# Gated block of pooling, memory attention, stick-breaking attention and feed-forward

A Trainium2 kernel in Tile, and a series of changes to it. Each change is traced through the code, then its result is given.

The kernel normalizes `x`, runs a pooling branch, an attention over a memory and a stick-breaking attention, gates the three branches, merges them and ends with a feed-forward part. Most fp32 matrix products are made from three matmuls over high and low `F32R` parts (`mm3`), and `pairs` computes a two-by-two block product with seven block products over the operands `A["11"]` to `A["S4"]`, all but `A["21"]`. TensorE writes eight PSUM banks shared out over the pools `pa`, `pz`, `pt` and `pv`. ScalarE and VectorE split and evacuate, and DMAs on the sync and GpSimd queues move weights and the intermediate DRAM tiles such as `gated`. The scheduler derives waits from the accesses of each tile. The order of first writes in the code decides who gets the next free slot of a tag.

## The inputs

The reference program's inputs, by name, type and shape:

~~~text
x: float32 [1, 1024, 1024]
mem: float32 [1, 256, 1024]
norm_mix_pre: float32 [1, 1024]
w_in: float32 [1, 1024, 5376]
w_pool_mix: float32 [1, 4, 128, 128]
pool_scale: float32 [1, 512]
w_pool_o: float32 [1, 512, 1024]
w_sb_o: float32 [1, 512, 1024]
norm_mem: float32 [1, 1024]
w_mem_kv: float32 [1, 1024, 512]
w_x_o: float32 [1, 256, 1024]
w_out: float32 [1, 1024, 1024]
norm_mix_post: float32 [1, 1024]
norm_ffn_pre: float32 [1, 1024]
w_ffn_in: float32 [1, 1024, 5632]
w_ffn_out: float32 [1, 2816, 1024]
norm_ffn_post: float32 [1, 1024]
~~~

## The kernel

This version passes the check below. Parts that the changes do not touch are left out, as marked.

~~~python
from contextlib import ExitStack
import concourse.bass as bass
import concourse.tile as tile
from concourse import mybir
from concourse.masks import make_identity
from concourse._compat import with_exitstack
F32 = mybir.dt.float32
F32R = mybir.dt.float32r
AF = mybir.ActivationFunctionType
ALU = mybir.AluOpType
PSUM = bass.MemoryType.PSUM
P = 128
D = 1024
KT = D // P
S = 1024
C = 512
NC = S // C
MEM = 256
NH = 8
HD = 64
XH = 4
DFF = 2816
NFF = DFF // P
EPS = 1e-6
SCALE = 0.125
LEAD = 8
HOLD = 3
EARLY = 3
PAIRED = 6
FILL_FIRST = 4
FILL_LAST = 8
TB = C // P
G_PRE, G_MEM, G_FPRE, G_POOL = 0, 8, 16, 24
@with_exitstack
def hybrid_block(
    ctx: ExitStack,
    tc: tile.TileContext,
    x: bass.AP,
# ... lines 39 to 47 left out
    w_xq: bass.AP,
    w_gate: bass.AP,
    w_mix: bass.AP,
    w_pool_o: bass.AP,
# ... lines 52 to 59 left out
):
    nc = tc.nc
    const = ctx.enter_context(tc.tile_pool(name="const", bufs=1))
    act = ctx.enter_context(tc.tile_pool(name="act", bufs=32))
    wpool = ctx.enter_context(tc.tile_pool(name="w", bufs=6))
    ap_ = ctx.enter_context(tc.tile_pool(name="a", bufs=16))
    b1p = ctx.enter_context(tc.tile_pool(name="b1", bufs=8))
    b2p = ctx.enter_context(tc.tile_pool(name="b2", bufs=8))
    cp = ctx.enter_context(tc.tile_pool(name="c", bufs=12))
    dp = ctx.enter_context(tc.tile_pool(name="d", bufs=6))
    rp = ctx.enter_context(tc.tile_pool(name="r", bufs=4))
    small = ctx.enter_context(tc.tile_pool(name="small", bufs=3))
    dram = ctx.enter_context(tc.tile_pool(name="dram", bufs=1, space=bass.MemoryType.DRAM))
    pa = ctx.enter_context(tc.tile_pool(name="pa", bufs=3, space=PSUM))
    pz = ctx.enter_context(tc.tile_pool(name="pz", bufs=2, space=PSUM))
    pt = ctx.enter_context(tc.tile_pool(name="pt", bufs=2, space=PSUM))
    pv = ctx.enter_context(tc.tile_pool(name="pv", bufs=1, space=PSUM))
    def t_act():
        return act.tile([P, C], F32R, tag="act", name="act")
    def t_a(dt=F32):
        return ap_.tile([P, C], dt, tag="a", name="a")
    def t_b1(dt=F32):
        return b1p.tile([P, C], dt, tag="b1", name="b1")
    def t_b2(dt=F32):
        return b2p.tile([P, C], dt, tag="b2", name="b2")
    def t_c(dt=F32):
        return cp.tile([P, C + 16], dt, tag="c", name="c")
    def t_d(dt=F32):
        return dp.tile([P, C + 16], dt, tag="d", name="d")
    def t_g():
        return small.tile([P, C], F32, tag="g", name="g", bufs=2)
    def t_r(dt=F32):
        return rp.tile([P, C + 16], dt, tag="r", name="r")
    def load(dst, src, queue=nc.sync):
        if dst.dtype == F32R and queue is not nc.gpsimd:
            dst, src = dst.bitcast(F32), src.bitcast(F32)
        tc.keep_in_program_order(queue.dma_start(dst, src))
    def ps_a():
        return pa.tile([P, C], F32, tag="pa", name="pa")
    def ps_z():
        return pz.tile([P, C], F32, tag="pz", name="pz")
    def ps_t():
        return pt.tile([P, C], F32, tag="pt", name="pt")
    def ps_v():
        return pv.tile([P, C], F32, tag="pv", name="pv")
    g_sb = const.tile([P, 28], F32, name="g_sb")
    nc.gpsimd.dma_start(g_sb, gains)
    ident = const.tile([P, P], F32, name="ident")
    make_identity(nc, ident)
    ones = const.tile([P, P], F32, name="ones")
    nc.vector.memset(ones, 1.0)
    mhalf = const.tile([P, 4], F32, name="mhalf")
    nc.vector.memset(mhalf, -0.5)
    zero = const.tile([P, 1], F32, name="zero")
    nc.vector.memset(zero, 0.0)
    warm = const.tile([P, 1], F32, name="warm")
# ... lines 116 to 119 left out
    rcnt = const.tile([P, 16], F32, name="rcnt")
    for k in range(16):
        nc.gpsimd.memset(rcnt[:, k : k + 1], 1.0 / (16 - k))
    def gain(base, k):
        return g_sb[:, base + k : base + k + 1]
    def split(src, n=C, lo=nc.vector, into=None):
        ws = wpool.tile([P, C], F32, tag="ws", name="ws", bufs=3)
        load(ws[:, :n], src)
        if into is None:
            wh = wpool.tile([P, C], F32R, tag="wh", name="wh", bufs=5)
            wl = wpool.tile([P, C], F32R, tag="wl", name="wl", bufs=5)
        else:
            wh, wl = into(), into()
        with tc.high_priority():
            nc.scalar.copy(wh[:, :n], ws[:, :n])
            lo.tensor_sub(wl[:, :n], ws[:, :n], wh[:, :n].bitcast(F32))
        return wh, wl
    def mm3(ps, lh, ll, rh, rl, first, last, onto=False):
        nc.tensor.matmul(ps, lh, rh, start=first, stop=False, skip_group_check=onto)
        nc.tensor.matmul(ps, lh, rl, start=False, stop=False, skip_group_check=onto)
        nc.tensor.matmul(ps, ll, rh, start=False, stop=last, skip_group_check=onto)
    def split_ps(hi, lo, ps):
        nc.scalar.copy(hi, ps)
        nc.vector.tensor_sub(lo, ps, hi.bitcast(F32))
    def inv_root(v, n):
        r = small.tile([P, 4], F32, tag="rc", name="rc")
        nc.gpsimd.tensor_tensor(r[:, :n], v[:, :n], mhalf[:, :n], ALU.pow)
        return r
    def rms_rows(ssum, width, pc, dst):
        nb = width // P
        for b in range(nb):
            nc.tensor.matmul(
                pc[:, b : b + 1], ssum[:, b * P : (b + 1) * P], ones[:, 0:1], start=True, stop=True
            )
        v = small.tile([P, 4], F32, tag="rv", name="rv")
        nc.vector.tensor_scalar(v[:, :nb], pc[:, :nb], 1.0 / D, EPS, ALU.mult, ALU.add)
        r = inv_root(v, nb)
        diag = t_r()
        for b in range(nb):
            nc.vector.tensor_scalar(
                diag[:, b * P : (b + 1) * P], ident, r[:, b : b + 1], None, ALU.mult
            )
        pb = ps_t()
        nc.tensor.matmul(pb[:, :width], ones, diag[:, :width], start=True, stop=True)
        nc.scalar.copy(dst[:, :width], pb[:, :width])
        return r
    xgh = [[t_a(F32R) for _ in range(NC)] for _ in range(KT)]
    xgl = [[None] * NC for _ in range(KT)]
    ssum = [t_r()[:, :C] for _ in range(NC)]
    pp = [[ps_a(), ps_a()], [ps_a(), ps_z()], [ps_z(), ps_v()], [None, None]]
    w_units = [None] * KT
    def pool_step(k):
        wh, wl = w_units[k]
        for g in range(3):
            for c in range(NC):
                gs = slice(g * P, (g + 1) * P)
                mm3(pp[g][c], wh[:, gs], wl[:, gs], xgh[k][c], xgl[k][c], k == 0, k == KT - 1)
    for k in range(KT):
        for c in range(NC):
            xr = t_d()[:, :C]
            load(xr, x[k, c])
            if c == 0:
                w_units[k] = split(w_pool[k], 3 * P)
            nc.scalar.activation(xgh[k][c], xr, AF.Copy, scale=gain(G_PRE, k))
            xgl[k][c] = (t_b1 if k < 4 else t_b2)(F32R)
            nc.vector.scalar_tensor_tensor(
                xgl[k][c], xr, gain(G_PRE, k), xgh[k][c].bitcast(F32), ALU.mult, ALU.subtract
            )
            if k == 0:
                nc.scalar.activation(ssum[c], xr, AF.Square)
            else:
                sq = t_c()[:, :C]
                nc.scalar.activation(sq, xr, AF.Square)
                nc.vector.tensor_add(ssum[c], ssum[c], sq)
        if k > 3:
            pool_step(k - 4)
    HK = KT // 2
    A = {n: [None] * HK for n in ("11", "12", "21", "22", "S1", "S2", "S3", "S4")}
    def parts(src, hi, lo, eng=nc.vector):
        nc.scalar.copy(hi, src)
        eng.tensor_sub(lo, src, hi.bitcast(F32))
        return hi, lo
    def normed_x(k, c, t):
        load(t, x[k, c])
        nc.vector.scalar_tensor_tensor(t, t, gain(G_PRE, k), rbc[c], ALU.mult, ALU.mult)
        return t
    msum = t_c()
    mr = [t_c()[:, :C] for _ in range(4)]
    for q in range(4):
        load(mr[q].rearrange("p (k m) -> p k m", k=2), mem[:, 2 * q : 2 * q + 2, :])
    mnh, mnl = [], []
    for q in range(4):
        h, l = t_act(), t_act()
        for i in range(2):
            k, s = 2 * q + i, slice(i * MEM, (i + 1) * MEM)
            nc.scalar.activation(h[:, s], mr[q][:, s], AF.Copy, scale=gain(G_MEM, k))
            nc.vector.scalar_tensor_tensor(
                l[:, s], mr[q][:, s], gain(G_MEM, k), h[:, s].bitcast(F32),
                ALU.mult, ALU.subtract,
            )
            mnh.append(h[:, s])
            mnl.append(l[:, s])
    units = [split(w_pool_l[half]) for half in range(2)]
    pc = ps_t()
    rbc = []
    a11 = []
    for c in range(NC):
        rb = t_r()[:, :C]
        rms_rows(ssum[c], C, pc[:, c * TB : (c + 1) * TB], rb)
        rbc.append(rb)
        pool_step(4 + c)
        if c == 1:
            first_mk = [split(w_mk[0, half]) for half in range(2)]
            first_gate = [t_g(), t_g()]
            for half in range(2):
                load(first_gate[half], w_gate[KT, half])
        else:
            for q in range(HK):
                a11.append(normed_x(q, 0, t_c()[:, :C]))
                A["11"][q] = parts(a11[q], t_act(), t_act())
    for q in range(4):
        sq = t_c()[:, :C]
        nc.scalar.activation(sq, mr[q], AF.Square)
        if q == 0:
            msq = sq
        else:
            nc.vector.tensor_add(msq, msq, sq)
    nc.vector.tensor_add(msum[:, :MEM], msq[:, :MEM], msq[:, MEM:])
    for k in range(6, KT):
        pool_step(k)
    for q in range(HK):
        u = normed_x(q + HK, 0, t_d()[:, :C])
        A["12"][q] = parts(u, t_act(), t_act())
    raw_d = [
        [dram.tile([P, C], F32, name=f"raw{g}{c}") for c in range(NC)] for g in range(4)
    ]
    pp[3] = [ps_a(), ps_a()]
    def keep_raw(g, c):
        t = t_c()[:, :C]
        nc.scalar.copy(t, pp[g][c])
        nc.gpsimd.dma_start(raw_d[g][c], t)
    for g in range(3):
        for c in range(NC):
            keep_raw(g, c)
    for c in range(NC):
# ... lines 265 to 267 left out
        keep_raw(3, c)
    rmb = t_c()
    rm = rms_rows(msum, MEM, pc[:, NC * TB :], rmb)
    def project(src, m, cs=range(NC), lo=nc.vector, ps=ps_a):
        accs = {c: ps() for c in cs}
        for half in range(2):
            wh, wl = split(src[m, half], lo=lo)
            for c in cs:
                for q in range(4):
                    k, qs = half * 4 + q, slice(q * P, (q + 1) * P)
                    ah, al = A[("1", "2")[c] + ("1", "2")[half]][q]
                    mm3(accs[c], wh[:, qs], wl[:, qs], ah, al, k == 0, k == KT - 1)
        return accs
    def stack_k(ps, n, hi, lo):
        nc.scalar.copy(hi[0][:HD, :n], ps[:HD, :n])
        nc.scalar.copy(hi[1][HD:, :n], ps[HD:, :n])
        nc.vector.tensor_sub(lo[0][:HD, :n], ps[:HD, :n], hi[0][:HD, :n].bitcast(F32))
        nc.vector.tensor_sub(lo[1][HD:, :n], ps[HD:, :n], hi[1][HD:, :n].bitcast(F32))
        for t in (hi, lo):
            nc.gpsimd.dma_start(t[0][HD:, :n], t[0][:HD, :n])
            nc.gpsimd.dma_start(t[1][:HD, :n], t[1][HD:, :n])
    def split_v(ps, n_heads, dst, scale=None):
        v = dst.rearrange("p (a b d) -> p a b d", b=4, d=HD)[:, : n_heads // 2]
        pv_ = ps[:, : n_heads * HD].rearrange("p (a b d) -> p a b d", b=2, d=HD)
        if scale is None:
            nc.scalar.copy(v[:, :, 0:4:3, :], pv_)
            nc.vector.tensor_sub(v[:, :, 1:3, :], pv_, v[:, :, 0:4:3, :].bitcast(F32))
            return
        nc.scalar.activation(v[:, :, 0:4:3, :], pv_, AF.Copy, scale=scale)
        for a in range(n_heads // 2):
            nc.vector.scalar_tensor_tensor(
                v[:, a, 1:3, :], pv_[:, a], scale, v[:, a, 0:4:3, :].bitcast(F32),
                ALU.mult, ALU.subtract,
            )
    def add_halves(ps, n, e, dst):
        own, other = (slice(0, HD), slice(HD, P)) if e == 0 else (slice(HD, P), slice(0, HD))
        t = small.tile([P, MEM], F32, tag="t", name="t", bufs=2)
        nc.scalar.copy(t[own, :n], ps[other, :n])
        nc.vector.tensor_add(dst[own], ps[own, :n], t[own, :n])
    mkh = [t_c(F32R)[:, :C] for _ in range(2)]
    mkl = [t_c(F32R)[:, :C] for _ in range(2)]
    for p in range(2):
        pk = ps_a()
        for half in range(2):
            wh, wl = first_mk[half] if p == 0 else split(w_mk[p, half])
# ... lines 313 to 317 left out
        mk = small.tile([P, MEM], F32, tag="t", name="t", bufs=2)
        nc.vector.tensor_mul(mk, pk[:, :MEM], rmb[:, :MEM])
        stack_k(mk, MEM, hi, lo)
    mv = [t_c(F32R)[:, :C] for _ in range(2)]
    pmv = [ps_a(), ps_a()]
    for q in range(4):
        wh, wl = split(w_mv[q])
# ... lines 325 to 334 left out
    def w_parts(u, lo=nc.vector):
        wh = wpool.tile([P, C], F32R, tag="wh", name="wh", bufs=5)
        wl = wpool.tile([P, C], F32R, tag="wl", name="wl", bufs=5)
        return parts(u, wh, wl, lo)
    def product(ps, w, a, first=False):
        wh, wl = w
        for q in range(HK):
            qs = slice(q * P, (q + 1) * P)
            ah, al = A[a][q]
            mm3(ps, wh[:, qs], wl[:, qs], ah, al, first and q == 0, q == HK - 1, not first)
    def copied(ps):
        t = t_c()[:, :C]
        nc.scalar.copy(t, ps)
        return t
    def aside():
        if background:
            background.pop(0)()
    background = []
    def quarters(src, m):
        raw = [[None, None], [None, None]]
        for h, i in ((0, 0), (1, 0), (0, 1), (1, 1)):
            raw[h][i] = t_b2()
            load(raw[h][i], src[m + i, h])
        return raw
    def opening(raw, sink, other=ps_a):
        (b11, b12), (b21, b22) = raw
        X, Y = ps_a(), other()
        product(X, w_parts(b11), "11", True)
        p1 = copied(X)
        product(Y, w_parts(b21), "12", True)
        nc.vector.tensor_add(p1, Y, p1)
        sink(0, 0, p1)
        return X
    def pairs(jobs, raws=None):
        raws = raws or [jobs[0][0]()]
        ahead = len(raws)
        opened = [opening(raws[j], jobs[j][1], (ps_a, ps_z)[j]) for j in range(ahead)]
        for j, (_, sink) in enumerate(jobs):
            (b11, b12), (b21, b22) = raws[j]
            if len(raws) == j + 1 < len(jobs):
                raws.append(jobs[j + 1][0]())
            X, Y = opened[j], ps_a()
            t = b11
            nc.vector.tensor_sub(t, b12, t)
            product(Y, w_parts(t), "S1", True)
            s5 = copied(Y)
            aside()
            nc.vector.tensor_sub(t, b22, t)
            product(X, w_parts(t), "S2")
            s2 = copied(X)
            product(Y, w_parts(b22), "S4")
            nc.vector.tensor_add(s2, Y, s2)
            sink(0, 1, s2)
            aside()
            nc.vector.tensor_sub(b12, b22, b12)
            product(X, w_parts(b12), "S3")
            nc.vector.tensor_add(s5, X, s5)
            sink(1, 1, s5)
            nc.vector.tensor_sub(b21, b21, t)
            if len(opened) == j + 1 < len(jobs):
                opened.append(opening(raws[j + 1], jobs[j + 1][1]))
            product(X, w_parts(b21), "22")
            sink(1, 0, X)
            aside()
    gated = [
        [[dram.tile([P, C], F32, name=f"gt{b}{m}{c}") for c in range(NC)] for m in range(KT)]
        for b in range(3)
    ]
    def to_gate(b, m):
        def sink(c, i, t):
            u = t_g() if c == 1 and i == 0 else t
            nc.scalar.activation(u, t, AF.Sigmoid)
            nc.gpsimd.dma_start(gated[b][m + i][c], u)
        return sink
    gate_accs = {}
    def gate_step(t, half, c, w):
        wh, wl = w
        if half == 0:
            gate_accs[t, c] = ps_a()
        for q in range(HK):
            qs = slice(q * P, (q + 1) * P)
            ah, al = A[("1", "2")[c] + ("1", "2")[half]][q]
            mm3(
                gate_accs[t, c], wh[:, qs], wl[:, qs], ah, al,
                half == 0 and q == 0, half == 1 and q == HK - 1,
            )
        if half == 1:
            gt = t_g()
            nc.scalar.activation(gt, gate_accs.pop((t, c)), AF.Sigmoid)
            nc.gpsimd.dma_start(gated[t // KT][t % KT][c], gt)
    def early(m):
        for half in range(2):
            w = w_parts(first_gate[half]) if m == 0 else split(w_gate[KT + m, half])
            gate_step(KT + m, half, 0, w)
    early(0)
    sums, a22 = [None] * HK, [None] * HK
    for q in range(HK):
        room = t_d if q < 3 else t_r
        sums[q], a22[q] = normed_x(q, 1, room()[:, :C]), normed_x(q + HK, 1, room()[:, :C])
        nc.vector.tensor_add(sums[q], sums[q], a22[q])
        A["S1"][q] = parts(sums[q], t_act(), t_act())
    xq_raws = [quarters(w_xq, 0)]
    early(1)
    xq_raws.append(quarters(w_q, 0))
    early(2)
    for q in range(HK):
        nc.vector.tensor_sub(sums[q], sums[q], a11[q])
        A["S2"][q] = parts(sums[q], t_a(F32R), t_a(F32R))
    for q in range(HK):
        u = t_c()[:, :C]
        nc.vector.tensor_sub(u, A["12"][q][0].bitcast(F32), sums[q])
        nc.vector.tensor_add(u, A["12"][q][1].bitcast(F32), u)
        A["S4"][q] = parts(u, t_a(F32R), t_a(F32R))
    for q in range(HK):
        nc.vector.tensor_sub(sums[q], a22[q], sums[q])
        A["S3"][q] = parts(sums[q], t_b1(F32R), t_b1(F32R))
    for q in range(HK):
        A["22"][q] = parts(a22[q], t_act(), t_act())
    def part_tiles(name, n):
        return [
            [[dram.tile([P, C], F32R, name=f"{name}{p}{c}{i}") for i in range(2)] for c in range(NC)]
            for p in range(n)
        ]
    xq_d, q_d, k_d = part_tiles("xq", 2), part_tiles("q", 4), part_tiles("k", 4)
    def to_parts(dst, m):
        def sink(c, i, t):
            hi, lo = parts(t, t_d(F32R)[:, :C], t_d(F32R)[:, :C])
            for u, d in zip((hi, lo), dst[m + i][c]):
                nc.gpsimd.dma_start(d, u)
        return sink
    def stacked(dst, src, e):
        r = slice(e * HD, (e + 1) * HD)
        load(dst[:HD], src[e][r])
        load(dst[HD:], src[1 - e][r])
    def twice(dst, src, e):
        for half in (slice(0, HD), slice(HD, P)):
            load(dst[half], src[e * HD : (e + 1) * HD])
    xo_d = [
        [[dram.tile([P, C], F32R, name=f"xo{p}{c}{i}") for i in range(2)] for c in range(NC)]
        for p in range(2)
    ]
    def scores(h, t2):
        if t2 == 0:
            xq[h] = [t_r(F32R)[:, :C] for _ in range(NC)]
            for c in range(NC):
                stacked(xq[h][c], xq_d[h // 2][c], h % 2)
        ms = slice(h % 2 * MEM, (h % 2 + 1) * MEM)
        z, ew = ps_z(), t_c()[:, :C]
        st = small.tile([P, 8], F32, tag="st", name="st")
        for i in range(2):
            b, zs = 2 * (t2 % 2) + i, slice(i * MEM, (i + 1) * MEM)
            q = xq[h][t2 // 2][:, b * P : (b + 1) * P]
            nc.tensor.matmul(z[:, zs], q, mkh[h // 2][:, ms], start=True, stop=False)
            nc.tensor.matmul(z[:, zs], q, mkl[h // 2][:, ms], start=False, stop=True)
            nc.vector.reduce_max(st[:, i : i + 1], z[:, zs], axis=mybir.AxisListType.X)
        nc.vector.tensor_scalar(st[:, 2:4], st[:, 0:2], -SCALE, None, ALU.mult)
        for i in range(2):
            zs = slice(i * MEM, (i + 1) * MEM)
# ... lines 493 to 497 left out
        for i in range(2):
            zs = slice(i * MEM, (i + 1) * MEM)
            nc.vector.tensor_scalar(ew[:, zs], ew[:, zs], st[:, 6 + i : 7 + i], None, ALU.mult)
        return ew
    def recalled(h, ew, dst):
        ptr = ps_t()
        for i in range(2):
# ... lines 505 to 513 left out
        for b in range(2):
# ... lines 515 to 517 left out
            nc.tensor.matmul(po[:, :MEM], vs, ah[:, cs], start=False, stop=b == 1)
        add_halves(po, MEM, h % 2, dst)
    xq = [None] * XH
    units = [(h, t2) for h in range(XH) for t2 in range(4)]
    ready = {}
    xo = [None] * NC
    def recall(n):
        def step():
# ... lines 526 to 528 left out
            if n % 8 == 0:
                xo[:] = [t_g() for _ in range(NC)]
            if n + 1 < len(units):
                ready[n + 1] = scores(*units[n + 1])
            recalled(h, ready.pop(n), xo[t2 // 2][:, (t2 % 2) * MEM : (t2 % 2 + 1) * MEM])
            if n % 8 == 7:
                for c in range(NC):
                    oh, ol = parts(xo[c], t_d(F32R)[:, :C], t_d(F32R)[:, :C])
                    nc.gpsimd.dma_start(xo_d[h // 2][c][0], oh)
                    nc.gpsimd.dma_start(xo_d[h // 2][c][1], ol)
        return step
    ph = [[None] * NC for _ in range(4)]
    pl = [[None] * NC for _ in range(4)]
    ph_d = part_tiles("ph", 4)
    def pooled(g, c):
        def step():
            win = 2 << g
            p_in = t_c()
            load(p_in[:, :C], raw_d[g][c])
            if c == 1:
                nc.vector.memset(p_in[:, C:], 0.0)
            else:
                load(p_in[:, C:], raw_d[g][1][:, :16])
                nc.vector.tensor_mul(p_in[:, C:], p_in[:, C:], rbc[1][:, :16])
            nc.vector.tensor_mul(p_in[:, :C], p_in[:, :C], rbc[c])
            s = p_in
            step_, width = 1, C + 16
            while step_ < win:
                width -= step_
                nxt = t_c()
                nc.vector.tensor_add(nxt[:, :width], s[:, :width], s[:, step_ : step_ + width])
                s = nxt
                step_ *= 2
            e = slice(C - win + 1, C)
            if c == 1:
                fix = small.tile([P, 16], F32, tag="fix", name="fix")
                nc.vector.tensor_mul(fix[:, : win - 1], s[:, e], rcnt[:, 17 - win :])
            mixed = s[:, :C]
            nc.vector.scalar_tensor_tensor(
                mixed, mixed, 1.0 / win, p_in[:, :C], ALU.mult, ALU.subtract
            )
            if c == 1:
                nc.vector.tensor_sub(mixed[:, e], fix[:, : win - 1], p_in[:, e])
            mh, ml = parts(mixed, t_d(F32R)[:, :C], t_d(F32R)[:, :C])
            pm = ps_v()
            gs = slice(g * P, (g + 1) * P)
            mm3(pm, mix_h[:, gs], mix_l[:, gs], mh, ml, True, True)
            hi, lo = t_d(F32R)[:, :C], t_d(F32R)[:, :C]
            nc.scalar.activation(hi, pm, AF.Copy, scale=gain(G_POOL, g))
            nc.vector.scalar_tensor_tensor(
                lo, pm, gain(G_POOL, g), hi.bitcast(F32), ALU.mult, ALU.subtract
            )
            for t, d in zip((hi, lo), ph_d[g][c]):
                nc.gpsimd.dma_start(d, t)
        return step
    heads = {}
    def fetch(p, c):
# ... lines 586 to 588 left out
        for e in range(2):
            for tiles in (qst, kh, kl):
                tiles[e][c] = t_c(F32R)[:, :C]
            stacked(qst[e][c], q_d[p][c], e)
            twice(kl[e][c], k_d[p][c][1], e)
            twice(kh[e][c], k_d[p][c][0], e)
        if p % 2 == 0 and c == 1:
            for j in range(KT - 1, -1, -1):
                v = v_sb[j][p // 2] = t_a(F32R)
                load(v, v_d[j][p // 2])
    mix_h, mix_l = split(w_mix)
    v_sb = [[None, None] for _ in range(KT)]
    v_d = [
        [dram.tile([P, C], F32R, name=f"v{j}{h}") for h in range(2)] for j in range(KT)
    ]
    def second_q():
        background.extend(recall(n) for n in range(len(units)))
        background.extend(pooled(g, c) for g in range(4) for c in (1, 0))
        background.append(lambda: fetch(0, 0))
        return quarters(w_q, 2)
    pairs(
        [
            (None, to_parts(xq_d, 0)),
# ... lines 612 to 615 left out
    )
    pairs([(lambda m=m: quarters(w_k, m), to_parts(k_d, m)) for m in (0, 2)])
    W = C // 2
    raw = [[[None, None], [None, None]], [[None, None], [None, None]]]
    for h, i in ((0, 0), (1, 0), (0, 1), (1, 1)):
        for j in range(2):
            raw[h][i][j] = t_b2()
            for q in range(2):
                load(
                    raw[h][i][j][:, q * W : (q + 1) * W],
                    w_v[h * HK + 2 * j + q, :, i * W : (i + 1) * W],
                )
    def v_product(banks, ws, a, first=False):
        for b in range(TB):
            ps = banks[b // 2][:, (b % 2) * W : (b % 2 + 1) * W]
            bs = slice(b * P, (b + 1) * P)
            for k in range(HK):
                ah, al = A[a][k]
                wh, wl = ws[k // 2]
                qs = slice((k % 2) * W, (k % 2 + 1) * W)
                mm3(
                    ps, ah[:, bs], al[:, bs], wh[:, qs], wl[:, qs],
                    first and k == 0 and b % 2 == 0, k == HK - 1, not first or b % 2 == 1,
                )
    def two(us):
        return [w_parts(u) for u in us]
    def to_values(c, i, ts):
        for b in range(TB):
            t = t_d(F32R)[:, :C]
            split_v(ts[b // 2][:, (b % 2) * W : (b % 2 + 1) * W], 4, t)
            nc.gpsimd.dma_start(v_d[c * TB + b][i], t)
    def sub2(dst, x_, y_):
        for j in range(2):
            nc.vector.tensor_sub(dst[j], x_[j], y_[j])
    (b11, b12), (b21, b22) = raw
    X, Y = [ps_a(), ps_a()], [ps_a(), ps_z()]
    v_product(Y, two(b21), "12", True)
    p2 = [copied(t) for t in Y]
    aside()
    v_product(X, two(b11), "11", True)
    for i in range(2):
        nc.vector.tensor_add(p2[i], X[i], p2[i])
    to_values(0, 0, p2)
    aside()
    sub2(b11, b12, b11)
    v_product(Y, two(b11), "S1", True)
    s5 = [copied(t) for t in Y]
    aside()
    sub2(b11, b22, b11)
    v_product(X, two(b11), "S2")
    s2 = [copied(t) for t in X]
    aside()
    v_product(Y, two(b22), "S4")
    for i in range(2):
        nc.vector.tensor_add(s2[i], Y[i], s2[i])
    to_values(0, 1, s2)
    aside()
    sub2(b12, b22, b12)
    v_product(X, two(b12), "S3")
    for i in range(2):
        nc.vector.tensor_add(s5[i], X[i], s5[i])
    to_values(1, 1, s5)
    aside()
    sub2(b21, b21, b11)
    v_product(X, two(b21), "22")
    to_values(1, 0, X)
    pairs([(lambda m=m: quarters(w_gate, m), to_gate(0, m)) for m in range(0, PAIRED, 2)])
    while background:
        aside()
    for q in range(HK):
        u = normed_x(q, 1, t_d()[:, :C])
        A["21"][q] = parts(u, t_act(), t_act())
    later = [
        (b * KT + m, half, c)
        for b in range(3)
        for m in range(PAIRED if b == 0 else 0, KT)
        for half in range(2)
        for c in range(1 if b == 1 and m < EARLY else 0, NC)
    ]
    gate_units = list(dict.fromkeys((t, half) for t, half, _ in later))
    gate_w = {}
    def gate_load():
        if gate_units:
            t, half = gate_units.pop(0)
            ws = wpool.tile([P, C], F32, tag="ws", name="ws", bufs=3)
            load(ws, w_gate[t, half])
            gate_w[t, half] = ws
    def fill(n):
        for _ in range(n):
            t, half, c = later.pop(0)
            if gate_w[t, half].__class__ is not tuple:
                gate_w[t, half] = w_parts(gate_w[t, half])
                gate_load()
            gate_step(t, half, c, gate_w[t, half])
    for _ in range(3):
        gate_load()
    def sticks(qst, kh, kl, t2, e):
        att = {}
        carry = {}
        for c in range(t2 // 2, NC):
            rows = {}
            for i in (2 * t2, 2 * t2 + 1):
                qb = qst[e][i // 4][:, (i % 4) * P : (i % 4 + 1) * P]
                lo = (i % 4) * P if c == i // 4 else 0
                z = ps_z()
                nc.tensor.matmul(z[:, lo:], qb, kl[e][c][:, lo:], start=True, stop=False)
                nc.tensor.matmul(z[:, lo:], qb, kh[e][c][:, lo:], start=False, stop=True)
                sg, rest = t_b2(), t_a()
                nc.scalar.activation(rest[:, lo:], z[:, lo:], AF.Sigmoid, scale=-SCALE)
                nc.scalar.activation(sg[:, lo:], z[:, lo:], AF.Sigmoid, scale=SCALE)
                if c == i // 4:
                    for t, at, fill in ((rest, lo, 1.0), (sg, lo, 0.0)):
                        nc.gpsimd.affine_select(
                            t[:, at : at + P], t[:, at : at + P], [[1, P]], ALU.is_gt, fill,
                            base=0, channel_multiplier=-1,
                        )
                rows[i] = lo, sg, rest
            for i, (lo, sg, rest) in rows.items():
                ex = t_r()
                start = 1.0 if c == i // 4 else carry[i][:, C : C + 1]
                if c == i // 4:
                    nc.gpsimd.memset(ex[:, lo : lo + 1], 1.0)
                else:
                    nc.gpsimd.tensor_copy(ex[:, lo : lo + 1], start)
                nc.vector.tensor_tensor_scan(
                    ex[:, lo + 1 : C + 1], rest[:, lo:], zero.broadcast_to([P, C - lo]), start,
                    ALU.mult, ALU.add,
                )
                carry[i] = ex
# ... lines 745 to 747 left out
        return att
    def values(t2, e, h, att, dst):
        po = ps_v()
        for j2 in range(t2, 4):
# ... lines 752 to 781 left out
    def stick_unit(p, t2, e):
        if (t2, e) == (0, 0):
            fetch(p, 1)
        if (t2, e) == (2, 0) and p < 3:
            fetch(p + 1, 0)
        return sticks(*heads[p], t2, e)
# ... lines 788 to 801 left out
    def w_merge(m):
        x_unit = split(w_x_o[m // 2], lo=nc.gpsimd) if m % 2 == 0 else merge_w[-1][0]
        merge_w.append(
            (x_unit, split(w_sb_o[m], lo=nc.gpsimd), split(w_pool_o[m], lo=nc.gpsimd))
        )
# ... lines 807 to 863 left out
    def mean_squares(st, v, n):
        nc.gpsimd.tensor_tensor(v[:, :n], st[:, :n], st[:, n : 2 * n], ALU.add)
        nc.gpsimd.tensor_scalar(v[:, :n], v[:, :n], EPS, None, ALU.add)
    hid_d = [[dram.tile([P, C], F32, name=f"hid{t}{h}") for h in range(2)] for t in range(KT)]
# ... lines 868 to 870 left out
    for c in range(NC):
        st = small.tile([P, 8], F32, tag="st1", name="st1")
# ... lines 873 to 889 left out
        v = small.tile([P, 4], F32, tag="rv", name="rv")
        mean_squares(st, v, TB)
        r = inv_root(v, TB)
        st = small.tile([P, 8], F32, tag="st1", name="st1")
# ... lines 894 to 904 left out
        v = small.tile([P, 4], F32, tag="rv", name="rv")
# ... lines 906 to 914 left out
        def normed(k, tile_):
            pn = ps_z() if c == 0 else ps_t() if k // HK == 0 else ps_v()
            for b in range(TB):
                nc.tensor.transpose(
                    pn[:, b * P : (b + 1) * P], hn[b][k // 4][:, (k % 4) * P : (k % 4 + 1) * P], ident
                )
            raw = tile_()[:, :C]
            nc.scalar.activation(raw, pn, AF.Copy, scale=gain(G_FPRE, k))
            return raw
        if c == 0:
            for k in range(KT):
                raw1[k] = normed(k, t_b1 if k < HK else t_c)
                A["11" if k < HK else "12"][k % HK] = parts(raw1[k], t_act(), t_act())
    def b_half(j, half, up=0, tile_=t_b2):
        u = tile_()
        load(u, w_ffn_in[2 * j + up, half])
        return u
    def opening(j, hold=True, lo=nc.vector):
        X = ps_a() if hold else ps_z()
        Z = ps_z() if j < LEAD else ps_t()
        product(X, split(w_ffn_in[2 * j, 0], lo=lo), "11", True)
        p1 = copied(X)
        product(Z, split(w_ffn_in[2 * j, 1], lo=lo), "12", True)
        g1 = p1 if hold else t_c()[:, :C]
        nc.vector.tensor_add(g1, Z, p1)
        nc.scalar.activation(g1, g1, AF.Silu)
        if hold:
            return X, g1
        d = [dram.tile([P, C], F32, name=f"open{j}_{i}") for i in range(2)]
        nc.gpsimd.dma_start(d[0], p1)
        nc.gpsimd.dma_start(d[1], g1)
        return None, d
# ... lines 947 to 966 left out
    HF = NFF // 2
    ff_d = {
        n: [dram.tile([P, C], F32, name=f"ff{n}_{k}") for k in range(HF)]
        for n in ("11", "12", "21", "22", "S1", "S2", "S3", "S4")
    }
    def keep(n, k, t):
        nc.gpsimd.dma_start(ff_d[n][k], t)
    def halves(j):
        return [[b_half(j, i, u) for u in range(2)] for i in range(2)]
    def added(ps, t):
        u = t_c()[:, :C]
        nc.vector.tensor_add(u, ps, t)
        return u
    raw = halves(0)
    for j in range(NFF):
# ... lines 982 to 989 left out
        if not held:
            X = ps_a()
# ... lines 992 to 998 left out
        Y = ps_z()
        t = wpool.tile([P, C], F32, tag="ws", name="ws", bufs=3)
# ... lines 1001 to 1041 left out
    X = [ps_a(), ps_a(), ps_a(), ps_v()]
    Y = [ps_z(), ps_z(), ps_t(), ps_t()]
    slots = [t_a] * 12 + [lambda: act.tile([P, C], F32, tag="act", name="act")] * 32
    wu = {}
    def w_raw(i, h, k):
        if (i, h, k) not in wu:
            u = slots.pop()()
            load(u, w_ffn_out[i * HF + k, h])
            wu[i, h, k] = u
        return wu[i, h, k]
    T = [None] * HF
# ... lines 1053 to 1073 left out
    def a_of(n, k):
        u = t_b2()
        load(u, ff_d[n][k])
        return parts(u, t_d(F32R)[:, :C], t_d(F32R)[:, :C])
    def out_product(banks, a, b, first=False):
        for k in range(HF):
            ah, al = a_of(a, k)
            wh, wl = w_parts(b_of(b, k))
            for i in range(TB):
                bs = slice(i * P, (i + 1) * P)
                mm3(banks[i], ah[:, bs], al[:, bs], wh, wl, first and k == 0, k == HF - 1, not first)
    def add_bank(t, ps):
        nc.vector.tensor_add(t, ps, t)
# ... lines 1087 to 1104 left out
    def residual(t):
        res = [t_b2(), t_b2()]
        for h in range(2):
            load(res[h], hid_d[t][h])
        return res
    def finish(t, first_ps, res):
        st = small.tile([P, 8], F32, tag="st1", name="st1")
# ... lines 1112 to 1118 left out
        v = small.tile([P, 4], F32, tag="rv", name="rv")
# ... lines 1120 to 1146 left out
_INS = [
# ... lines 1148 to 1150 left out
def kernel(**inputs):
# ... lines 1152 to 1155 left out
    def columns(w):
        return w.reshape(2, 4, P, -1, P).transpose(3, 0, 2, 1, 4).reshape(-1, 2, P, C)
    def rows(w, per):
        return w.reshape(-1, P, w.shape[1] // (P * per), P * per).transpose(2, 1, 0, 3).reshape(w.shape[1] // (P * per), P, -1)
    def vec(g):
        return g.reshape(-1, P).T
# ... lines 1162 to 1198 left out
    for name in _INS:
        v = np.ascontiguousarray(arrays[name])
        feeds[f"in_{name}_dram"] = v
        args.append(
            nc.dram_tensor(
# ... lines 1204 to 1206 left out
    args.append(nc.dram_tensor("out_0_dram", (KT, P, D), F32, kind="ExternalOutput").ap())
# ... lines 1208 to 1213 left out
~~~

## The check

Each version is built for the chip and then run in the instruction-level simulator with its race detector on. The run must end, and the outputs must be finite and agree with the reference within bounds. A version can fail by a data race (a PSUM bank conflict among them), a semaphore race, a deadlock, NaN or inf, wrong values, a read of memory that it has not written, or a refusal by the build. The simulator fills memory that was never written with NaN and refuses most reads of bytes that still belong to an earlier tile. Tile gives a tile its slot at its first write; tiles of one tag take their slots in the order in which the code first writes them, while other ready work may be reordered; a deadlock over slots is found when the kernel is built.

## Change 1, to the kernel above

~~~diff
--- before.py
+++ after.py
@@ -25,7 +25,7 @@
 SCALE = 0.125
 LEAD = 8
 HOLD = 3
-EARLY = 3
+EARLY = 4
 PAIRED = 6
 FILL_FIRST = 4
 FILL_LAST = 8
@@ -174,9 +174,14 @@
             for c in range(NC):
                 gs = slice(g * P, (g + 1) * P)
                 mm3(pp[g][c], wh[:, gs], wl[:, gs], xgh[k][c], xgl[k][c], k == 0, k == KT - 1)
+    xs = []
     for k in range(KT):
         for c in range(NC):
-            xr = t_d()[:, :C]
+            if c == 0:
+                xr = act.tile([P, C], F32, tag="act", name="act")
+                xs.append(xr)
+            else:
+                xr = t_d()[:, :C]
             load(xr, x[k, c])
             if c == 0:
                 w_units[k] = split(w_pool[k], 3 * P)
@@ -199,8 +204,9 @@
         nc.scalar.copy(hi, src)
         eng.tensor_sub(lo, src, hi.bitcast(F32))
         return hi, lo
-    def normed_x(k, c, t):
-        load(t, x[k, c])
+    def normed_x(k, c, t, kept=False):
+        if not kept:
+            load(t, x[k, c])
         nc.vector.scalar_tensor_tensor(t, t, gain(G_PRE, k), rbc[c], ALU.mult, ALU.mult)
         return t
     msum = t_c()
@@ -222,7 +228,6 @@
     units = [split(w_pool_l[half]) for half in range(2)]
     pc = ps_t()
     rbc = []
-    a11 = []
     for c in range(NC):
         rb = t_r()[:, :C]
         rms_rows(ssum[c], C, pc[:, c * TB : (c + 1) * TB], rb)
@@ -235,8 +240,7 @@
                 load(first_gate[half], w_gate[KT, half])
         else:
             for q in range(HK):
-                a11.append(normed_x(q, 0, t_c()[:, :C]))
-                A["11"][q] = parts(a11[q], t_act(), t_act())
+                A["11"][q] = parts(normed_x(q, 0, xs[q], True), t_act(), t_act())
     for q in range(4):
         sq = t_c()[:, :C]
         nc.scalar.activation(sq, mr[q], AF.Square)
@@ -248,8 +252,7 @@
     for k in range(6, KT):
         pool_step(k)
     for q in range(HK):
-        u = normed_x(q + HK, 0, t_d()[:, :C])
-        A["12"][q] = parts(u, t_act(), t_act())
+        A["12"][q] = parts(normed_x(q + HK, 0, xs[q + HK], True), t_act(), t_act())
     raw_d = [
         [dram.tile([P, C], F32, name=f"raw{g}{c}") for c in range(NC)] for g in range(4)
     ]
@@ -365,14 +368,16 @@
         nc.vector.tensor_add(p1, Y, p1)
         sink(0, 0, p1)
         return X
-    def pairs(jobs, raws=None):
+    def pairs(jobs, raws=None, beside_last=None):
         raws = raws or [jobs[0][0]()]
         ahead = len(raws)
         opened = [opening(raws[j], jobs[j][1], (ps_a, ps_z)[j]) for j in range(ahead)]
         for j, (_, sink) in enumerate(jobs):
             (b11, b12), (b21, b22) = raws[j]
-            if len(raws) == j + 1 < len(jobs):
+            if len(raws) == j + 1 and j + 1 < len(jobs):
                 raws.append(jobs[j + 1][0]())
+            elif beside_last is not None:
+                beside_last()
             X, Y = opened[j], ps_a()
             t = b11
             nc.vector.tensor_sub(t, b12, t)
@@ -437,13 +442,13 @@
     early(1)
     xq_raws.append(quarters(w_q, 0))
     early(2)
+    early(3)
     for q in range(HK):
-        nc.vector.tensor_sub(sums[q], sums[q], a11[q])
+        nc.vector.tensor_sub(sums[q], sums[q], xs[q])
         A["S2"][q] = parts(sums[q], t_a(F32R), t_a(F32R))
     for q in range(HK):
-        u = t_c()[:, :C]
-        nc.vector.tensor_sub(u, A["12"][q][0].bitcast(F32), sums[q])
-        nc.vector.tensor_add(u, A["12"][q][1].bitcast(F32), u)
+        u = xs[q + HK]
+        nc.vector.tensor_sub(u, u, sums[q])
         A["S4"][q] = parts(u, t_a(F32R), t_a(F32R))
     for q in range(HK):
         nc.vector.tensor_sub(sums[q], a22[q], sums[q])
@@ -679,12 +684,15 @@
     sub2(b21, b21, b11)
     v_product(X, two(b21), "22")
     to_values(1, 0, X)
-    pairs([(lambda m=m: quarters(w_gate, m), to_gate(0, m)) for m in range(0, PAIRED, 2)])
+    a21 = []
+    pairs(
+        [(lambda m=m: quarters(w_gate, m), to_gate(0, m)) for m in range(0, PAIRED, 2)],
+        beside_last=lambda: a21.extend(normed_x(q, 1, t_b2()) for q in range(HK)),
+    )
+    for q in range(HK):
+        A["21"][q] = parts(a21[q], t_act(), t_act())
     while background:
         aside()
-    for q in range(HK):
-        u = normed_x(q, 1, t_d()[:, :C])
-        A["21"][q] = parts(u, t_act(), t_act())
     later = [
         (b * KT + m, half, c)
         for b in range(3)
@@ -692,6 +700,7 @@
         for half in range(2)
         for c in range(1 if b == 1 and m < EARLY else 0, NC)
     ]
+    later[:2 * NC] = sorted(later[: 2 * NC], key=lambda n: (n[2], n[1]))
     gate_units = list(dict.fromkeys((t, half) for t, half, _ in later))
     gate_w = {}
     def gate_load():
~~~

The change keeps the `c == 0` tiles of `x` in `act` as `xs`, normalizes them in place, adds `early(3)` with `EARLY = 4`, loads `a21` through `beside_last`, and sorts the head of `later`. Two things are to be checked: whether the 32 `act` slots suffice while `xs` lives until `S2` and `S4`, and whether `b2` has room for `a21` beside the last job's quarters.

`xs` takes eight `act` slots, `mnh` and `mnl` eight, `A["11"]` and `A["12"]` eight each: 32 of 32. Normalizing in place needs none. `A["S1"]` takes the eight of the memory tiles, whose products with `w_mk` and `w_mv` stand before `early(0)`. `S2` and `S4` go to `t_a`, `S3` to `t_b1`. `xs[q]` is last read by the `S2` subtraction and `xs[q + HK]` by the `parts` of `S4`. `A["22"]` is written after both and takes their eight; no such reader waits for it. `A["21"]` follows `pairs` and takes the slots of `S1`.

The gate `pairs` has three jobs. At `j` of 0 and 1 it loads the next quarters; at 2 that condition is false and `beside_last` runs once. Job 2 holds four `b2` slots. Job 1's four were last read inside its own turn of the loop, earlier in the code, so the four `a21` loads take them: eight of eight.

`early(3)` stores `gated[1][3][0]`, which `later` now skips. `gate_units` is built after the sort, so weight loads and uses keep one order.

Verdict: it passes the check.

Result: the version passed the check.

## Change 2, on top of change 1

~~~diff
--- before.py
+++ after.py
@@ -25,7 +25,7 @@
 SCALE = 0.125
 LEAD = 8
 HOLD = 3
-EARLY = 4
+EARLY = 3
 PAIRED = 6
 FILL_FIRST = 4
 FILL_LAST = 8
@@ -358,47 +358,48 @@
         for h, i in ((0, 0), (1, 0), (0, 1), (1, 1)):
             raw[h][i] = t_b2()
             load(raw[h][i], src[m + i, h])
-        return raw
+        onto(raw[0][1], src[m + 1, 1])
+        return raw, src[m : m + 2]
+    def onto(t, src):
+        nc.gpsimd.dma_start(t, src, accum_op=ALU.add)
+    def less(t, ps):
+        nc.vector.scalar_tensor_tensor(t, ps, -1.0, t, ALU.mult, ALU.subtract)
     def opening(raw, sink, other=ps_a):
-        (b11, b12), (b21, b22) = raw
+        ((b11, _), (b21, _)), src = raw
         X, Y = ps_a(), other()
         product(X, w_parts(b11), "11", True)
+        onto(b11, src[1, 0])
         p1 = copied(X)
         product(Y, w_parts(b21), "12", True)
         nc.vector.tensor_add(p1, Y, p1)
         sink(0, 0, p1)
         return X
-    def pairs(jobs, raws=None, beside_last=None):
+    def pairs(jobs, raws=None):
         raws = raws or [jobs[0][0]()]
         ahead = len(raws)
         opened = [opening(raws[j], jobs[j][1], (ps_a, ps_z)[j]) for j in range(ahead)]
         for j, (_, sink) in enumerate(jobs):
-            (b11, b12), (b21, b22) = raws[j]
-            if len(raws) == j + 1 and j + 1 < len(jobs):
+            ((t, t3), (_, b22)), src = raws[j]
+            if len(raws) == j + 1 < len(jobs):
                 raws.append(jobs[j + 1][0]())
-            elif beside_last is not None:
-                beside_last()
             X, Y = opened[j], ps_a()
-            t = b11
-            nc.vector.tensor_sub(t, b12, t)
             product(Y, w_parts(t), "S1", True)
+            onto(t, src[1, 1])
             s5 = copied(Y)
             aside()
-            nc.vector.tensor_sub(t, b22, t)
             product(X, w_parts(t), "S2")
+            onto(t, src[0, 1])
             s2 = copied(X)
             product(Y, w_parts(b22), "S4")
-            nc.vector.tensor_add(s2, Y, s2)
+            less(s2, Y)
             sink(0, 1, s2)
             aside()
-            nc.vector.tensor_sub(b12, b22, b12)
-            product(X, w_parts(b12), "S3")
-            nc.vector.tensor_add(s5, X, s5)
+            product(X, w_parts(t3), "S3")
+            less(s5, X)
             sink(1, 1, s5)
-            nc.vector.tensor_sub(b21, b21, t)
             if len(opened) == j + 1 < len(jobs):
                 opened.append(opening(raws[j + 1], jobs[j + 1][1]))
-            product(X, w_parts(b21), "22")
+            product(X, w_parts(t), "22")
             sink(1, 0, X)
             aside()
     gated = [
@@ -436,22 +437,25 @@
     for q in range(HK):
         room = t_d if q < 3 else t_r
         sums[q], a22[q] = normed_x(q, 1, room()[:, :C]), normed_x(q + HK, 1, room()[:, :C])
-        nc.vector.tensor_add(sums[q], sums[q], a22[q])
+        nc.vector.tensor_sub(sums[q], a22[q], sums[q])
         A["S1"][q] = parts(sums[q], t_act(), t_act())
     xq_raws = [quarters(w_xq, 0)]
     early(1)
     xq_raws.append(quarters(w_q, 0))
     early(2)
-    early(3)
     for q in range(HK):
-        nc.vector.tensor_sub(sums[q], sums[q], xs[q])
+        nc.vector.scalar_tensor_tensor(
+            sums[q], sums[q], -1.0, xs[q], ALU.mult, ALU.subtract
+        )
         A["S2"][q] = parts(sums[q], t_a(F32R), t_a(F32R))
     for q in range(HK):
         u = xs[q + HK]
-        nc.vector.tensor_sub(u, u, sums[q])
+        nc.vector.scalar_tensor_tensor(u, u, -1.0, sums[q], ALU.mult, ALU.subtract)
         A["S4"][q] = parts(u, t_a(F32R), t_a(F32R))
     for q in range(HK):
-        nc.vector.tensor_sub(sums[q], a22[q], sums[q])
+        nc.vector.scalar_tensor_tensor(
+            sums[q], sums[q], -1.0, a22[q], ALU.mult, ALU.subtract
+        )
         A["S3"][q] = parts(sums[q], t_b1(F32R), t_b1(F32R))
     for q in range(HK):
         A["22"][q] = parts(a22[q], t_act(), t_act())
@@ -649,9 +653,9 @@
             t = t_d(F32R)[:, :C]
             split_v(ts[b // 2][:, (b % 2) * W : (b % 2 + 1) * W], 4, t)
             nc.gpsimd.dma_start(v_d[c * TB + b][i], t)
-    def sub2(dst, x_, y_):
+    def add2(dst, x_):
         for j in range(2):
-            nc.vector.tensor_sub(dst[j], x_[j], y_[j])
+            nc.vector.tensor_add(dst[j], dst[j], x_[j])
     (b11, b12), (b21, b22) = raw
     X, Y = [ps_a(), ps_a()], [ps_a(), ps_z()]
     v_product(Y, two(b21), "12", True)
@@ -662,37 +666,34 @@
         nc.vector.tensor_add(p2[i], X[i], p2[i])
     to_values(0, 0, p2)
     aside()
-    sub2(b11, b12, b11)
+    add2(b11, b12)
     v_product(Y, two(b11), "S1", True)
     s5 = [copied(t) for t in Y]
     aside()
-    sub2(b11, b22, b11)
+    add2(b11, b22)
     v_product(X, two(b11), "S2")
     s2 = [copied(t) for t in X]
     aside()
     v_product(Y, two(b22), "S4")
     for i in range(2):
-        nc.vector.tensor_add(s2[i], Y[i], s2[i])
+        less(s2[i], Y[i])
     to_values(0, 1, s2)
     aside()
-    sub2(b12, b22, b12)
+    add2(b12, b22)
     v_product(X, two(b12), "S3")
     for i in range(2):
-        nc.vector.tensor_add(s5[i], X[i], s5[i])
+        less(s5[i], X[i])
     to_values(1, 1, s5)
     aside()
-    sub2(b21, b21, b11)
+    add2(b21, b11)
     v_product(X, two(b21), "22")
     to_values(1, 0, X)
-    a21 = []
-    pairs(
-        [(lambda m=m: quarters(w_gate, m), to_gate(0, m)) for m in range(0, PAIRED, 2)],
-        beside_last=lambda: a21.extend(normed_x(q, 1, t_b2()) for q in range(HK)),
-    )
-    for q in range(HK):
-        A["21"][q] = parts(a21[q], t_act(), t_act())
+    pairs([(lambda m=m: quarters(w_gate, m), to_gate(0, m)) for m in range(0, PAIRED, 2)])
     while background:
         aside()
+    for q in range(HK):
+        u = normed_x(q, 1, t_d()[:, :C])
+        A["21"][q] = parts(u, t_act(), t_act())
     later = [
         (b * KT + m, half, c)
         for b in range(3)
@@ -700,7 +701,6 @@
         for half in range(2)
         for c in range(1 if b == 1 and m < EARLY else 0, NC)
     ]
-    later[:2 * NC] = sorted(later[: 2 * NC], key=lambda n: (n[2], n[1]))
     gate_units = list(dict.fromkeys((t, half) for t, half, _ in later))
     gate_w = {}
     def gate_load():
~~~

The change forms the weight sums in `pairs` with accumulating DMAs through `onto`, flips signs in the steps that form `S1` to `S4` and two of the outputs, and restores `EARLY = 3` and the `t_d` tiles for `A["21"]`. Two things are to be checked: whether the new signs with `less` and `add2` give the same four products, and whether each `onto` is ordered against every other access of its tile.

The operands are `S1` = A22 − A21, `S2` = A21 − A22 − A11, `S4` = −A12 − `S2` and `S3` = A11 − A21. Tile `t` grows to b11+b12, then +b22, then +b21; `t3` is b12+b22. After `S2` and `S4`, X + Y is −(A11·b12 + A12·b22), and `less(s2, Y)` forms −Y − s2. After `S3`, X + s5 is −(A21·b12 + A22·b22), negated by `less(s5, X)`. Adding A22 times the full sum leaves A21·b11 + A22·b21 in X. `add2` builds the same four sums for the values. All four blocks hold.

Each `onto` writes a `b2` tile from the GpSimd queue. The Trainium skill, "DMA: Bandwidth & Descriptors", places accumulation on that queue and asks for a wait on the earlier DMA's semaphore. The tile is the DMA's output, so the scheduler makes it wait for the load or the earlier `onto` and for the copy and subtraction of the preceding `w_parts`; the next `w_parts` waits for its completion. The weights in DRAM are only read.

`early(0)` to `early(2)` match `EARLY = 3`, and `A["21"]` takes the slots of `S1`.

Verdict: it passes the check.

Result: the version passed the check.

## Change 3, on top of change 1

~~~diff
--- before.py
+++ after.py
@@ -359,19 +359,21 @@
             raw[h][i] = t_b2()
             load(raw[h][i], src[m + i, h])
         return raw
-    def opening(raw, sink, other=ps_a):
+    def opening(raw, sink, other=ps_a, bank=ps_a):
         (b11, b12), (b21, b22) = raw
-        X, Y = ps_a(), other()
+        X, Y = bank(), other()
         product(X, w_parts(b11), "11", True)
         p1 = copied(X)
         product(Y, w_parts(b21), "12", True)
         nc.vector.tensor_add(p1, Y, p1)
         sink(0, 0, p1)
         return X
-    def pairs(jobs, raws=None, beside_last=None):
+    def pairs(jobs, raws=None, beside_last=None, first=ps_a):
         raws = raws or [jobs[0][0]()]
         ahead = len(raws)
-        opened = [opening(raws[j], jobs[j][1], (ps_a, ps_z)[j]) for j in range(ahead)]
+        opened = [
+            opening(raws[j], jobs[j][1], (ps_a, ps_z)[j], (first, ps_a)[j]) for j in range(ahead)
+        ]
         for j, (_, sink) in enumerate(jobs):
             (b11, b12), (b21, b22) = raws[j]
             if len(raws) == j + 1 and j + 1 < len(jobs):
@@ -574,7 +576,7 @@
             )
             if c == 1:
                 nc.vector.tensor_sub(mixed[:, e], fix[:, : win - 1], p_in[:, e])
-            mh, ml = parts(mixed, t_d(F32R)[:, :C], t_d(F32R)[:, :C])
+            mh, ml = parts(mixed, t_r(F32R)[:, :C], t_r(F32R)[:, :C])
             pm = ps_v()
             gs = slice(g * P, (g + 1) * P)
             mm3(pm, mix_h[:, gs], mix_l[:, gs], mh, ml, True, True)
@@ -653,7 +655,7 @@
         for j in range(2):
             nc.vector.tensor_sub(dst[j], x_[j], y_[j])
     (b11, b12), (b21, b22) = raw
-    X, Y = [ps_a(), ps_a()], [ps_a(), ps_z()]
+    Y, X = [ps_a(), ps_z()], [ps_a(), ps_a()]
     v_product(Y, two(b21), "12", True)
     p2 = [copied(t) for t in Y]
     aside()
@@ -684,15 +686,12 @@
     sub2(b21, b21, b11)
     v_product(X, two(b21), "22")
     to_values(1, 0, X)
-    a21 = []
-    pairs(
-        [(lambda m=m: quarters(w_gate, m), to_gate(0, m)) for m in range(0, PAIRED, 2)],
-        beside_last=lambda: a21.extend(normed_x(q, 1, t_b2()) for q in range(HK)),
-    )
-    for q in range(HK):
-        A["21"][q] = parts(a21[q], t_act(), t_act())
+    pairs([(lambda m=m: quarters(w_gate, m), to_gate(0, m)) for m in range(0, PAIRED, 2)])
     while background:
         aside()
+    for q in range(HK):
+        u = normed_x(q, 1, t_d()[:, :C])
+        A["21"][q] = parts(u, t_act(), t_act())
     later = [
         (b * KT + m, half, c)
         for b in range(3)
@@ -700,7 +699,6 @@
         for half in range(2)
         for c in range(1 if b == 1 and m < EARLY else 0, NC)
     ]
-    later[:2 * NC] = sorted(later[: 2 * NC], key=lambda n: (n[2], n[1]))
     gate_units = list(dict.fromkeys((t, half) for t, half, _ in later))
     gate_w = {}
     def gate_load():
~~~

The change lists `Y` before `X` for the value products, moves `mh` and `ml` in `pooled` to `t_r`, adds bank parameters to `opening` and `pairs`, and drops the use of `beside_last` and the sort of `later`. Two things are to be checked: whether `rp` has slots for `mh` and `ml` beside `rbc` and `xq`, and whether `pa` and `pz` slots free in first-write order.

`rp` has four slots. `rbc[0]` holds one until the last `pooled` step, and `rbc[1]` one until `normed_x(q, 1, t_d()[:, :C])`. `xq[h]` holds two, read by the matmuls of `scores`. `background` lists 16 recalls before the eight `pooled` steps, and unit 15, the last, is scored inside `recall(14)`. Its matmuls therefore stand before the first `mh`, and `mh` and `ml` take the two slots of `xq[3]`. Each later `pooled` step waits for the three matmuls of the step before it, which need nothing further from `rp`.

A slot is given at the first write, so listing `Y` first moves nothing: `v_product(Y, ...)` already came before `v_product(X, ...)`. `Y[0]`, `X[0]` and `X[1]` fill the three `pa` slots, and `Y[1]` takes one of two in `pz`, leaving one for `scores`. In `pairs`, `bank` and `first` default to `ps_a`; `Y` is last read into `s2` before the next opening, so `X` and the opening's two banks make three.

Unsorted, `later` opens `(6, 0)` and `(6, 1)`, two `pa` banks. `A["21"]` takes the `act` slots of `S1`, last read inside `pairs`.

Verdict: it passes the check.

Result: the version passed the check.

## Change 4, on top of change 1

~~~diff
--- before.py
+++ after.py
@@ -25,7 +25,7 @@
 SCALE = 0.125
 LEAD = 8
 HOLD = 3
-EARLY = 4
+EARLY = 3
 PAIRED = 6
 FILL_FIRST = 4
 FILL_LAST = 8
@@ -368,16 +368,14 @@
         nc.vector.tensor_add(p1, Y, p1)
         sink(0, 0, p1)
         return X
-    def pairs(jobs, raws=None, beside_last=None):
+    def pairs(jobs, raws=None):
         raws = raws or [jobs[0][0]()]
         ahead = len(raws)
         opened = [opening(raws[j], jobs[j][1], (ps_a, ps_z)[j]) for j in range(ahead)]
         for j, (_, sink) in enumerate(jobs):
             (b11, b12), (b21, b22) = raws[j]
-            if len(raws) == j + 1 and j + 1 < len(jobs):
+            if len(raws) == j + 1 < len(jobs):
                 raws.append(jobs[j + 1][0]())
-            elif beside_last is not None:
-                beside_last()
             X, Y = opened[j], ps_a()
             t = b11
             nc.vector.tensor_sub(t, b12, t)
@@ -442,7 +440,6 @@
     early(1)
     xq_raws.append(quarters(w_q, 0))
     early(2)
-    early(3)
     for q in range(HK):
         nc.vector.tensor_sub(sums[q], sums[q], xs[q])
         A["S2"][q] = parts(sums[q], t_a(F32R), t_a(F32R))
@@ -684,15 +681,12 @@
     sub2(b21, b21, b11)
     v_product(X, two(b21), "22")
     to_values(1, 0, X)
-    a21 = []
-    pairs(
-        [(lambda m=m: quarters(w_gate, m), to_gate(0, m)) for m in range(0, PAIRED, 2)],
-        beside_last=lambda: a21.extend(normed_x(q, 1, t_b2()) for q in range(HK)),
-    )
-    for q in range(HK):
-        A["21"][q] = parts(a21[q], t_act(), t_act())
+    pairs([(lambda m=m: quarters(w_gate, m), to_gate(0, m)) for m in range(0, PAIRED, 2)])
     while background:
         aside()
+    for q in range(HK):
+        u = normed_x(q, 1, t_d()[:, :C])
+        A["21"][q] = parts(u, t_act(), t_act())
     later = [
         (b * KT + m, half, c)
         for b in range(3)
@@ -700,7 +694,6 @@
         for half in range(2)
         for c in range(1 if b == 1 and m < EARLY else 0, NC)
     ]
-    later[:2 * NC] = sorted(later[: 2 * NC], key=lambda n: (n[2], n[1]))
     gate_units = list(dict.fromkeys((t, half) for t, half, _ in later))
     gate_w = {}
     def gate_load():
~~~

The change sets `EARLY` back to 3, removes `early(3)`, `beside_last` and the sort of `later`, and fills `A["21"]` from `t_d` tiles after the background work, while `xs` stays. Two things are to be checked: whether `early` and `later` together write every `gated[1][m][0]`, and whether `act` slots come free for `A["22"]` and `A["21"]` in the order of their first writes.

`early(0)`, `early(1)` and `early(2)` run `gate_step` with t of 8, 9 and 10 at column 0 for both halves, so they store `gated[1][0][0]`, `gated[1][1][0]` and `gated[1][2][0]`. With `EARLY = 3`, `later` skips column 0 for exactly those three row blocks and lists `(11, 0, 0)` to `(15, 1, 0)`. Each of the eight column-0 tiles of branch 1 has one writer.

The first 32 `act` tiles are `xs`, `mnh` with `mnl`, `A["11"]` and `A["12"]`, eight each. `A["S1"]` takes the eight memory slots, since the loops over `w_mk` and `w_mv` stand before it. `xs[q]` is last read by the `S2` subtraction, and `xs[q + HK]` by the `parts` that writes `S4`; those results go to `t_a`. `A["22"]` comes next in the tag and takes the `xs` slots, and no reader of `xs` needs `A["22"]`.

`A["21"]` is the tag's next writer. It stands after the last `pairs`, whose final job holds the last `S1` product, so eight slots are free. Its inputs pass through `t_d` one at a time and end at `parts`.

Verdict: it passes the check.

Result: the version passed the check.

## Change 5, on top of change 2

~~~diff
--- before.py
+++ after.py
@@ -26,7 +26,7 @@
 LEAD = 8
 HOLD = 3
 EARLY = 3
-PAIRED = 6
+PAIRED = 8
 FILL_FIRST = 4
 FILL_LAST = 8
 TB = C // P
@@ -228,6 +228,7 @@
     units = [split(w_pool_l[half]) for half in range(2)]
     pc = ps_t()
     rbc = []
+    a11 = []
     for c in range(NC):
         rb = t_r()[:, :C]
         rms_rows(ssum[c], C, pc[:, c * TB : (c + 1) * TB], rb)
@@ -240,7 +241,8 @@
                 load(first_gate[half], w_gate[KT, half])
         else:
             for q in range(HK):
-                A["11"][q] = parts(normed_x(q, 0, xs[q], True), t_act(), t_act())
+                a11.append(normed_x(q, 0, t_c()[:, :C]))
+                A["11"][q] = parts(a11[q], t_act(), t_act())
     for q in range(4):
         sq = t_c()[:, :C]
         nc.scalar.activation(sq, mr[q], AF.Square)
~~~

The change raises `PAIRED` to 8 and builds `A["11"]` from `x` loaded again into `t_c` tiles held in `a11`. Two things are to be checked: whether the `xs[q]` that `S2` subtracts holds the normalized values of the `a11` block, and whether `later`, now without gate units of the first branch, still serves every call of `fill`.

`xs[q]` receives `x[q, 0]` through `load(xr, x[k, c])` and was normalized only by the in-place call `normed_x(q, 0, xs[q], True)`. That call is gone: `normed_x(q, 0, t_c()[:, :C])` loads a second copy, and gain and `rbc[0]` are applied to that copy. `A["11"]` is right, but `xs[q]` stays raw. The `S2` step still reads `xs[q]`, while `sums[q]` holds normalized blocks.

Let δ be A11 minus the raw block. `S2` is off by δ, and `S4` and `S3`, both formed from `sums[q]`, by −δ. Block (0, 0) uses A11 and A12 and is right. The error is −δ(b11 + b12) in block (0, 1), −δ·b11 in block (1, 1) and δ·b11 in block (1, 0). This enters the queries, keys, values and branch-0 gates.

At the second place, `pairs` now covers m of 0, 2, 4 and 6, hence `gated[0][0]` to `gated[0][7]`. `later` keeps 58 entries for branches 1 and 2, with `gate_units` derived from them, so every gate tile has a writer. The run has finite but wrong products.

Verdict: it gives wrong values.

Result: the version gave wrong values.

~~~text
output 0 (1, 1024, 1024): relative error 5.031e-01 (under 2e-2 is asked for); farthest at (0, 0, 619): 10.43204402923584 for -79.44198608398438
~~~

## Change 6, on top of change 1

~~~diff
--- before.py
+++ after.py
@@ -252,7 +252,8 @@
     for k in range(6, KT):
         pool_step(k)
     for q in range(HK):
-        A["12"][q] = parts(normed_x(q + HK, 0, xs[q + HK], True), t_act(), t_act())
+        u = normed_x(q + HK, 0, t_d()[:, :C])
+        A["12"][q] = parts(u, t_act(), t_act())
     raw_d = [
         [dram.tile([P, C], F32, name=f"raw{g}{c}") for c in range(NC)] for g in range(4)
     ]
@@ -574,7 +575,7 @@
             )
             if c == 1:
                 nc.vector.tensor_sub(mixed[:, e], fix[:, : win - 1], p_in[:, e])
-            mh, ml = parts(mixed, t_d(F32R)[:, :C], t_d(F32R)[:, :C])
+            mh, ml = parts(mixed, t_r(F32R)[:, :C], t_r(F32R)[:, :C])
             pm = ps_v()
             gs = slice(g * P, (g + 1) * P)
             mm3(pm, mix_h[:, gs], mix_l[:, gs], mh, ml, True, True)
~~~

The change builds `A["12"]` from `x` loaded again into `t_d` tiles and moves `mh` and `ml` in `pooled` to `t_r`. Two things are to be checked: whether `rp` has slots for `mh` and `ml` beside the live `rbc` and `xq` tiles, and whether `xs[q + HK]` holds the normalized block when `S4` is formed from it.

`rp` has four slots: `rbc` holds two, and `xq[h]` two until its matmuls in `scores`. The list `background` puts 16 recalls before the `pooled` steps, and `recall(14)` issues the scores of unit 15, the last. `mh` and `ml` therefore take the slots of `xq[3]`, and each further step waits for the preceding `mm3`. The move to `t_r` holds.

`xs[q + HK]` is filled by `load(xr, x[k, c])`. The in-place call `normed_x(q + HK, 0, xs[q + HK], True)` was what multiplied it by gain and `rbc[0]`. The new line loads `x` again into a `t_d` tile and normalizes that one, so `A["12"]` is right and `xs[q + HK]` stays raw. `u = xs[q + HK]` followed by `nc.vector.tensor_sub(u, u, sums[q])` then makes `S4` from a raw block minus a normalized `S2`.

Let ε be the raw block minus A12. `S4` is off by ε, and its product with `b22` goes to Y and through `s2` to `sink(0, 1, s2)`. Block (0, 1) of every paired product, and of the values, carries the error ε·b22.

Verdict: it gives wrong values.

Result: the version gave wrong values.

~~~text
output 0 (1, 1024, 1024): relative error 2.341e-01 (under 2e-2 is asked for); farthest at (0, 673, 293): 3.662973403930664 for -30.918315887451172
~~~

## Change 7, on top of change 2

~~~diff
--- before.py
+++ after.py
@@ -26,7 +26,7 @@
 LEAD = 8
 HOLD = 3
 EARLY = 3
-PAIRED = 6
+PAIRED = 8
 FILL_FIRST = 4
 FILL_LAST = 8
 TB = C // P
@@ -252,7 +252,8 @@
     for k in range(6, KT):
         pool_step(k)
     for q in range(HK):
-        A["12"][q] = parts(normed_x(q + HK, 0, xs[q + HK], True), t_act(), t_act())
+        u = normed_x(q + HK, 0, t_d()[:, :C])
+        A["12"][q] = parts(u, t_act(), t_act())
     raw_d = [
         [dram.tile([P, C], F32, name=f"raw{g}{c}") for c in range(NC)] for g in range(4)
     ]
~~~

The change raises `PAIRED` from 6 to 8 and builds `A["12"]` from `x` loaded again into `t_d` tiles. Two things are to be checked: whether `pairs` and `later` together write every `gated` tile and still serve every call of `fill`, and whether the `xs[q + HK]` from which `S4` is formed holds the normalized block.

The gate call of `pairs` runs m of 0, 2, 4 and 6, and the four sinks of each job store rows m and m + 1 in both columns: all 16 tiles of `gated[0]`. `early(0)` to `early(2)` store three column-0 tiles of branch 1, and `later` lists the other 13 of branch 1 and 16 of branch 2 in 58 half steps. `gate_units` is derived from the same list, so each entry `fill` pops has its weights. This place holds.

`xs[q + HK]` holds `x` as `load(xr, x[k, c])` brought it. The call that normalized it in place is replaced by `normed_x(q + HK, 0, t_d()[:, :C])`, which loads and scales a separate tile. `A["12"]` comes from that tile. `S4` still starts from `u = xs[q + HK]` and forms −u − `S2`, now with a raw block beside a normalized `S2`.

Let ε be the raw block minus A12. `S4` is off by −ε, Y by −ε·b22, and `less(s2, Y)` turns that into +ε·b22 in `sink(0, 1, s2)`. The value product does the same with `less(s2[i], Y[i])`. Block (0, 1) of queries, keys, values and branch-0 gates is wrong.

Verdict: it gives wrong values.

Result: the version gave wrong values.

~~~text
output 0 (1, 1024, 1024): relative error 2.526e-01 (under 2e-2 is asked for); farthest at (0, 673, 293): 5.308876037597656 for -30.918315887451172
~~~
